# Two-layer hybrid decoder: grouped token mixers and squared-ReLU feed-forward

A Trainium2 kernel in Tile, and a series of changes to it. Each change is traced through the code, then its result is given.

The kernel runs two layers over 512 tokens of width 1024, each with a group of token mixers and a feed-forward block whose down projection uses seven block products per quarter instead of eight. Weights and activations are split into a float32r high part and a remainder, and `three` sums three matmuls into one PSUM bank. Every operation is first recorded by `_Order`, which collects dependencies from the regions read and written; `schedule` then plays a timing model over five engines and `issue` emits the operations in the order it found. SBUF tiles come from tagged rings (37 `u`, 10 `big`, 3 `quad` slots) and the eight PSUM banks from the tags `acc`, `s`, `t` and `pv`. The waits between engines, and for slots, are placed by Tile from the emitted order.

## The inputs

The reference program's inputs, by name, type and shape:

~~~text
x: float32 [1, 512, 1024]
g_mix_norm: float32 [2, 1024]
w_in: float32 [2, 1024, 2724]
b_forget: float32 [2, 4]
g_sgu: float32 [2, 256]
w_spatial: float32 [2, 4, 128, 128]
b_spatial: float32 [2, 4, 128]
g_mla_q: float32 [2, 256]
w_uq: float32 [2, 256, 384]
g_mla_kv: float32 [2, 128]
w_ukv: float32 [2, 128, 512]
g_group_out: float32 [2, 1024]
w_out: float32 [2, 1024, 1024]
g_ffn_norm: float32 [2, 1024]
w_up: float32 [2, 1024, 4096]
w_down: float32 [2, 4096, 1024]
g_final: float32 [1024]
~~~

## The kernel

This version passes the check below. Parts that the changes do not touch are left out, as marked.

~~~python
from contextlib import ExitStack
import numpy as np
import concourse.bacc as bacc
import concourse.bass as bass
import concourse.tile as tile
from concourse import mybir
from concourse._compat import with_exitstack
from concourse.bass_utils import run_bass_kernel_spmd
F32 = mybir.dt.float32
F32R = mybir.dt.float32r
BF16 = mybir.dt.bfloat16
AF = mybir.ActivationFunctionType
ALU = mybir.AluOpType
AX = mybir.AxisListType
PSUM = bass.MemoryType.PSUM
P = 128
T = 512
NCH = T // P
DM = 1024
KD = DM // P
DEPTH = 2
NH = 4
HD = 64
GW = 256
DFF = 4096
EPS = 1e-6
NG2 = 420
ROPE_BASE = 10000.0
QBLK = 8
NU = 37
NW = 5
NBIG = 10
PV = {}
_o = 0
for _n, _w in (("mix", 8), ("ffn", 8), ("grp", 8), ("gq", 2), ("gkv", 1), ("bsp", 4), ("bf", 4)):
    PV[_n] = (_o, _w)
    _o += _w
NPV = _o
CC = {}
# ... lines 40 to 43 left out
NCC = _o
class _Tile:
    def __init__(self, od, pool, tag, bufs, shape, dtype, psum):
        self.pool, self.tag, self.bufs, self.shape, self.dtype, self.psum = pool, tag, bufs, shape, dtype, psum
        self.name = f"{tag}_{len(od.tiles)}"
        self.real = None
        self.left = 0
        self.seq = od.tag_n.setdefault(tag, [0, bufs, []])
        self.writes, self.reads = [], []
        self.held = False
        od.tiles.append(self)
    def view(self):
        n = int(np.prod(self.shape[1:]))
        return _View(self, (), 0, self.shape[0], np.arange(n, dtype=np.int32).reshape(self.shape[1:]), self.dtype)
    def get(self):
        if self.real is None:
            self.real = self.pool.tile(list(self.shape), self.dtype, tag=self.tag, bufs=self.bufs, name=self.name)
        return self.real
class _View:
    def __init__(self, tile, steps, p0, p1, idx, dtype):
        self.tile, self.steps, self.p0, self.p1, self.idx, self.dtype = tile, steps, p0, p1, idx, dtype
    @property
    def shape(self):
        return (self.p1 - self.p0,) + self.idx.shape
    def __getitem__(self, key):
        key = key if isinstance(key, tuple) else (key,)
        p0, p1, _ = key[0].indices(self.p1 - self.p0)
        idx = self.idx[key[1:]] if len(key) > 1 else self.idx
        return _View(self.tile, self.steps + (("i", key),), self.p0 + p0, self.p0 + p1, idx, self.dtype)
    def rearrange(self, pat, **kw):
        rhs = pat.split("->")[1].split()
        lhs = pat.split("->")[0].replace("(", " ( ").replace(")", " ) ").split()
        size, grp, d = dict(kw), None, 0
        for t in lhs[1:]:
            if t == "(":
                grp = []
            elif t == ")":
                n, miss = self.idx.shape[d], None
                for g in grp:
                    if g in size:
                        n //= size[g]
                    else:
                        miss = g
                if miss:
                    size[miss] = n
                grp, d = None, d + 1
            elif grp is not None:
                grp.append(t)
            else:
                size[t] = self.idx.shape[d]
                d += 1
        out, grp = [], None
        for t in pat.split("->")[1].replace("(", " ( ").replace(")", " ) ").split()[1:]:
            if t == "(":
                grp = 1
            elif t == ")":
                out.append(grp)
                grp = None
            elif grp is not None:
                grp *= size[t]
            else:
                out.append(size[t])
        return _View(self.tile, self.steps + (("r", pat, kw),), self.p0, self.p1, self.idx.reshape(out), self.dtype)
    def bitcast(self, dt):
        return _View(self.tile, self.steps + (("c", dt),), self.p0, self.p1, self.idx, dt)
    def to_broadcast(self, shape):
        return _View(self.tile, self.steps + (("b", shape),), self.p0, self.p1, np.broadcast_to(self.idx, shape[1:]), self.dtype)
    def get(self):
        ap = self.tile.get()
        for s in self.steps:
            if s[0] == "i":
                ap = ap[s[1]]
            elif s[0] == "r":
                ap = ap.rearrange(s[1], **s[2])
            elif s[0] == "c":
                ap = ap.bitcast(s[1])
            else:
                ap = ap.to_broadcast(s[1])
        return ap
    def region(self):
        if self.tile.psum:
            return (0, P, 0, 1 << 20)
        return (self.p0, self.p1, int(self.idx.min()), int(self.idx.max()) + 1)
def _meets(a, b):
    return a[0] < b[1] and b[0] < a[1] and a[2] < b[3] and b[2] < a[3]
class _Op:
    __slots__ = ("eng", "call", "cost", "lat", "succ", "npred", "ready", "tiles", "prio", "no", "start", "unit", "alt", "table")
class _Order:
    LAT = {"pe": 200.0, "act": 150.0, "dve": 130.0, "pool": 160.0, "sp": 1900.0}
    def __init__(self, nc):
        self.eng = {"pe": nc.tensor, "act": nc.scalar, "dve": nc.vector, "pool": nc.gpsimd, "sp": nc.sync}
        self.tiles, self.tag_n, self.ops = [], {}, []
        self.prio = 0.0
        self.unit = None
    def proxy(self, name):
        od = self
        class E:
            def __getattr__(self, fn):
                return lambda *a, **k: od.record(name, fn, a, k)
        return E()
    def copy(self, out, src):
        self.either(("dve", "tensor_copy", (out, src), {}), ("act", "copy", (out, src), {}))
    def scale(self, out, src, s):
        self.either(("dve", "tensor_scalar", (out, src, s, None), {"op0": ALU.mult}), ("act", "activation", (out, src, AF.Copy), {"scale": s}))
    def either(self, a, b):
        self.record(*a)
        o = self.ops[-1]
        o.alt = {a[0]: (o.cost, o.call), b[0]: (self.cost(b[0], b[1], b[2][0], [b[2][1]], b[3]), self.caller(*b))}
    def caller(self, eng, fn, args, kw):
        e = self.eng[eng]
        def call():
            g = lambda a: a.get() if isinstance(a, _View) else a
            getattr(e, fn)(*[g(a) for a in args], **{n: g(a) for n, a in kw.items()})
        return call
    def cost(self, eng, fn, out, ins, k):
        n = int(np.prod(out.shape[1:])) if isinstance(out, _View) else 0
        ps = any(v.tile.psum for v in ins)
        if eng == "pe":
            if fn == "transpose":
                return 109.0
            a, b = [v for v in ins if not v.tile.psum][-2:]
            n = int(np.prod(b.shape[1:]))
            if a.dtype == F32:
                return 2.16 * n / 2.4 if a.shape[-1] == HD else max(4 * n / 2.4 + 4, 208.0)
            return max(n / 2.4 + 13.3, 110.0)
        ptr = any(v.shape[1:] == (1,) for v in ins[1:] + [x for x in (k.get("scale"), k.get("bias")) if isinstance(x, _View)])
        if fn == "tensor_tensor_scan":
            return 70.0 + 2.08 * n
        if eng == "dve":
            ni = max([n] + [int(np.prod(v.shape[1:])) for v in ins])
            fast = fn in ("tensor_copy", "tensor_scalar") and not ps and not out.tile.psum
            return 68.0 + (62.0 if ptr and fn != "tensor_tensor" else 0.0) + (0.52 if fast else 1.042) * ni
        if eng == "act":
            return (52.0 if ps else 94.0) + (93.0 if ptr else 0.0) + 0.833 * n + (93.0 if k.get("accum_out") is not None else 0.0)
        if fn == "memset":
            return 100.0 + 0.5 * n
        if k.get("op") == ALU.pow:
            return 300.0 + 165.0 * n
        return 133.0 + 2.13 * n
    def record(self, eng, fn, args, kw):
        outs, ins = [], list(kw.pop("beside", ()))
        for i, a in enumerate(args):
            if isinstance(a, _View):
                (outs if i == 0 else ins).append(a)
        for n, a in kw.items():
            if isinstance(a, _View):
                (outs if n == "accum_out" else ins).append(a)
        o = _Op()
        adds = fn == "dma_start" and "accum_op" in kw
        o.eng = "pool" if adds else "sp" if fn == "dma_start" else eng
        o.no = len(self.ops)
        o.prio, o.unit = self.prio, self.unit
        if fn == "dma_start":
            v = (outs + ins)[0]
            o.cost = 1000.0 if adds else max(400.0, v.shape[0] * np.prod(v.shape[1:]) * 4 / 350.0)
        else:
            o.cost = self.cost(eng, fn, outs[0], ins, kw)
        o.lat = ADD_LAT if adds else self.LAT[o.eng]
        o.succ, o.npred, o.ready, o.start = [], 0, 0.0, None
        o.call = self.caller(eng, fn, args, kw)
        o.alt = None
        o.table = next((n for a, n in ((AF.Exp, "exp"), (AF.Tanh, "exp"), (AF.Ln, "ln")) if a in args), None) if eng == "act" else None
        deps = {}
        def dep(p):
            lat = p.lat
            if p.eng == o.eng == "pe":
                lat = 0.0
            elif o.eng in ("pool", "pe"):
                lat += 70.0
            deps[p.no] = max(deps.get(p.no, 0.0), lat)
        o.tiles = []
        for v, wr in [(x, False) for x in ins] + [(x, True) for x in outs]:
            t, r = v.tile, v.region()
            for p, q in t.writes:
                if p is not o and _meets(r, q):
                    dep(p)
            if wr:
# ... lines 221 to 240 left out
    def schedule(self):
        import heapq
        engs = ["pe", "act", "dve", "pool", "sp"]
        free = dict.fromkeys(engs, 0.0)
        cand = {e: [] for e in engs}
        live = dict.fromkeys(self.tag_n, 0)
        started = [-1]
        ev, order, tick = [], [], [0]
        def push(t, e):
            tick[0] += 1
            heapq.heappush(ev, (t, tick[0], e))
        def add(o):
            for e in o.alt or (o.eng,):
                cand[e].append(o)
                push(max(o.ready, free[e]), e)
        for o in self.ops:
            if o.npred == 0:
                add(o)
        waiting, table, first = {}, None, 1e9
        while ev:
            t, _, e = heapq.heappop(ev)
            if isinstance(e, _Tile):
                live[e.tag] -= 1
                for w in waiting.pop(e.tag, ()):
                    push(t, w)
                continue
            if free[e] > t:
                continue
            best = None
            for o in cand[e]:
                if o.ready > t:
                    continue
                key = o.prio
                if o.unit is not None and e in ("act", "dve"):
                    key = o.no - (URGENT if o.unit <= started[0] + 2 else 0.0)
                if best is not None and key >= best[0]:
                    continue
                ok = True
                for x in o.tiles:
                    if x.held:
                        continue
                    used, bufs, allt = live[x.tag], x.bufs, x.seq
                    if used >= bufs:
                        ok = False
                        waiting.setdefault(x.tag, set()).add(e)
                        break
                    early = x.no - allt[0]
                    if early > AHEAD or early > 0 and bufs - used <= min(RESERVE.get(x.tag, 0), early):
                        ok = False
                        waiting.setdefault(x.tag, set()).add(e)
                        break
                if ok:
# ... lines 293 to 305 left out
            for x in o.tiles:
# ... lines 307 to 311 left out
                while q[0] < len(q[2]) and q[2][q[0]].held:
                    q[0] += 1
                for w in waiting.pop(x.tag, ()):
                    push(t, w)
            if e == "pe":
# ... lines 317 to 327 left out
            for x in o.tiles:
                x.left -= 1
                if x.left == 0:
                    push(end + o.lat, x)
            for s, lat in o.succ:
                s.npred -= 1
                s.ready = max(s.ready, end + lat)
                if s.npred == 0:
                    add(s)
        assert len(order) == len(self.ops)
        self.total = max(free.values())
        return order
    def issue(self):
        for o in self.schedule():
            o.call()
URGENT = 1e9
ADD_LAT = 10000.0
TABLE_LOAD = 1300.0
PE_COLD = 4000.0
RESERVE = {"u": 16, "quad": 3, "big": 12}
AHEAD = 60
@with_exitstack
def hybrid_kernel(ctx: ExitStack, tc: tile.TileContext, xT_d, xt_d, par_d, sgu_d, gf_d, con_d, con2_d, wg2_d, win_d, wmla_d, wout_d, wup_d, wdn_d, out_d):
    nc = tc.nc
    od = _Order(nc)
    V, S, G, PE, Q = (od.proxy(n) for n in ("dve", "act", "pool", "pe", "sp"))
    const = ctx.enter_context(tc.tile_pool(name="const", bufs=1))
    wpool = ctx.enter_context(tc.tile_pool(name="wpool", bufs=1))
    up = ctx.enter_context(tc.tile_pool(name="up", bufs=1))
    sm = ctx.enter_context(tc.tile_pool(name="sm", bufs=1))
    psp = ctx.enter_context(tc.tile_pool(name="psp", bufs=1, space=PSUM))
    ctx.enter_context(tc.manual_schedule())
    def mk(pool, tag, bufs, shape, dt=F32, psum=False):
        return _Tile(od, pool, tag, bufs, shape, dt, psum).view()
    def cst(name, shape, dt=F32):
        return mk(const, name, 1, shape, dt)
    def psum(tag):
        return mk(psp, tag, {"acc": 2, "s": 3, "t": 2, "pv": 1}[tag], (P, T), psum=True)
    def u(dt=F32):
        return mk(up, "u", NU, (P, T), dt)
    def big():
        return mk(wpool, "big", NBIG, (P, 1024))
    def pair(dt=F32):
        t = big()
        t = t if dt == F32 else t.bitcast(dt)
        return t[:, 0:T], t[:, T:2 * T]
    def quad():
        return mk(up, "quad", 3, (P, 13 * P))
    def small(w=16, bufs=24):
        return mk(sm, f"sm{w}", bufs, (P, w))
    class prio:
        def __init__(self, ahead):
            self.ahead = ahead
        def __enter__(self):
            self.old = od.ahead
            od.ahead = self.ahead
        def __exit__(self, *a):
            od.ahead = self.old
    od.ahead = 0.0
    rec = od.record
    def record(*a):
        od.prio = len(od.ops) - od.ahead
        rec(*a)
    od.record = record
    def mm(out, a, b, start, stop, **kw):
        PE.matmul(out, a, b, start=start, stop=stop, **kw)
    def tr(out, a):
        PE.transpose(out, a, ident)
    def three(ps, ah, al, bh, bl, first, last, **kw):
        mm(ps, ah, bh, first, False, **kw)
        mm(ps, ah, bl, False, False, **kw)
        mm(ps, al, bh, False, last, **kw)
    chunk = lambda c: slice(c * P, (c + 1) * P)
    def split(dst_h, dst_l, src):
        S.copy(dst_h, src)
        V.tensor_tensor(dst_l, src, dst_h.bitcast(F32), op=ALU.subtract)
    nunit = [0]
    class Unit:
        def __init__(self, src, n=1024, nsplit=None, first=None, raw=None, by=None):
            k = nsplit or n
            self.no = nunit[0]
            nunit[0] += 1
            od.unit = self.no
            self.raw = raw
            if raw is None:
                self.raw = load(src, n, first, by=by)
            self.h = mk(wpool, "wh", NW, (P, 1024), F32R)
            self.l = mk(wpool, "wl", NW, (P, 1024), F32R)
            for c in ((0, k),) if first is None else ((0, first), (first, k)):
                cs = slice(*c)
                (od.copy if first else S.copy)(self.h[:, cs], self.raw[:, cs])
                V.tensor_tensor(self.l[:, cs], self.raw[:, cs], self.h[:, cs].bitcast(F32), op=ALU.subtract)
            od.unit = None
    def load(src, n=1024, first=None, tile=None, by=None):
        raw = big() if tile is None else tile
        for c in ((0, n),) if first is None else ((0, first), (first, n)):
            (by or Q).dma_start(raw[:, c[0]:c[1]], src[:, c[0]:c[1]])
        return raw
    def weights(ref, n, size=1024):
        return [Unit(ref(i), size) for i in range(n)]
    class using:
        def __init__(self, unit):
            self.no = unit.no
        def __enter__(self):
            od.unit = self.no
        def __exit__(self, *a):
            od.unit = None
    xt = cst("xt", (P, NCH, DM))
    par = cst("par", (P, DEPTH * NPV))
    sgu = cst("sgu", (P, DEPTH * GW))
    con = cst("con", (P, NCC))
    xk = [big() for _ in range(4)]
    xT = lambda k: xk[k // 2][:, k % 2 * T:(k % 2 + 1) * T]
    two = lambda t: t.rearrange("p (k t) -> p k t", k=2)
    Q.dma_start(xT(0), xT_d[:, 0])
    S.dma_start(par, par_d)
    g2w = [Unit(wg2_d[0, 0], 2 * NG2, first=NG2, by=S)]
    Q.dma_start(xT(1), xT_d[:, 1])
    Q.dma_start(two(xk[1]), xT_d[:, 2:4])
    g2w += weights(lambda i: wg2_d[0, i + 1], 1, 2 * NG2)
    Q.dma_start(two(xk[2]), xT_d[:, 4:6])
    g2w += weights(lambda i: wg2_d[0, i + 2], 1, 2 * NG2)
    Q.dma_start(two(xk[3]), xT_d[:, 6:8])
    g2w += weights(lambda i: wg2_d[0, i + 3], 1, 2 * NG2)
    def C(n):
        o, w = CC[n]
        return con[:, o:o + w]
    def later(a, b):
        Q.dma_start(con[:, a:b], con_d[:, a:b])
    def PR(n, l):
        o, w = PV[n]
        return par[:, l * NPV + o:l * NPV + o + w]
    ident, tri = C("ident"), C("tri")
    ones = cst("ones", (P, P))
# ... lines 462 to 473 left out
    G.memset(mwide[:, 0:T - P], 0.0)
    def rsqrt(dst, src, scale, eps):
        n = src.shape[-1]
        ms = small()
        V.tensor_scalar(ms[:, :n], src, scale, eps, op0=ALU.mult, op1=ALU.add)
        G.tensor_tensor(dst, ms[:, :n], mhalf[:, :n], op=ALU.pow)
    def split_gain(src, g, to=None):
        h, lo = to or (u(F32R), u(F32R))
        S.activation(h, src, AF.Copy, scale=g)
        V.scalar_tensor_tensor(lo, src, g, h.bitcast(F32), op0=ALU.mult, op1=ALU.subtract)
        return h, lo
    def tok_rsqrt(acc, n, eps):
        ah, al = u(F32R), u(F32R)
        split(ah, al, acc)
        pt = psum("t")
        mm(pt, onesr, ah, True, False)
        mm(pt, onesr, al, False, True)
        ms, r = small(), small()
        for c in range(NCH):
            V.tensor_tensor_reduce(acc[:, chunk(c)], pt[:, chunk(c)], ident, 1.0 / n, eps, op0=ALU.mult, op1=ALU.add, accum_out=ms[:, c:c + 1])
        G.tensor_tensor(r[:, 0:NCH], ms[:, 0:NCH], mhalf[:, 0:NCH], op=ALU.pow)
        return r
    h4 = lambda t: t.rearrange("p (h d) -> p h d", h=NH)
    def bcast_tok(r):
        rh, rl = mk(sm, "smr", 4, (P, 4), F32R), small()
        V.tensor_copy(rh, r[:, 0:NCH])
        V.tensor_tensor(rl[:, 0:NCH], r[:, 0:NCH], rh.bitcast(F32), op=ALU.subtract)
        dh, dl = u(F32R), u(F32R)
        for d, x in ((dh, rh.bitcast(F32)), (dl, rl)):
            V.tensor_tensor(h4(d), ident[:, None, :].to_broadcast([P, NCH, P]), x[:, 0:NCH, None].to_broadcast([P, NCH, P]), op=ALU.mult)
        pb = psum("t")
        mm(pb, onesr, dh, True, False)
        mm(pb, onesr, dl, False, True)
        return pb
    h8 = lambda t: t.rearrange("p (h d) -> p h d", h=8)
    class Norm:
        def __init__(self, g):
            self.g = g
            self.h, self.l = [None] * KD, [None] * KD
            self.acc = None
        def feed(self, k):
            xk = xT(k)
            self.h[k], self.l[k] = split_gain(xk, self.g[:, k:k + 1])
            first = self.acc is None
            if first:
                self.acc = u()
            sq = self.acc if first else u()
            S.activation(sq, xk, AF.Square)
            if not first:
                (G if k < KD - 2 else V).tensor_tensor(self.acc, self.acc, sq, op=ALU.add)
        def finish(self):
            self.r = tok_rsqrt(self.acc, DM, EPS)
            self.rbc = u()
            V.tensor_copy(self.rbc, bcast_tok(self.r))
    x2 = lambda c, hf: xt[:, c, hf * T:(hf + 1) * T]
    class TokNorm:
        def __init__(self, g):
            self.g = g
            self.h, self.l = [None] * KD, [None] * KD
            self.ss = small(16)
        def feed(self, c, hf):
            S.activation(u(), x2(c, hf), AF.Square, scale=DM ** -0.5, accum_out=self.ss[:, 2 * c + hf:2 * c + hf + 1])
        def turn(self, hf):
            for k in range(4 * hf, 4 * hf + 4):
                tp = psum("t")
                for c in range(NCH):
                    tr(tp[:, chunk(c)], xt[:, c, k * P:(k + 1) * P])
                self.h[k], self.l[k] = split_gain(tp, self.g[:, k:k + 1])
        def mean(self):
            ms = small()
            V.scalar_tensor_tensor(ms[:, 0:NCH], self.ss[:, 0:8:2], EPS, self.ss[:, 1:8:2], op0=ALU.add, op1=ALU.add)
            return ms
        def square(self):
            self.r2 = small()
            V.reciprocal(self.r2[:, 0:NCH], self.mean()[:, 0:NCH])
        def finish(self):
            self.r = small()
            G.tensor_tensor(self.r[:, 0:NCH], self.mean()[:, 0:NCH], mhalf[:, 0:NCH], op=ALU.pow)
            self.rbc = u()
            V.tensor_copy(self.rbc, bcast_tok(self.r))
    def tok_group(us, ncols, nrm, evac, banks):
        kper = KD // len(us)
        step = len(banks)
        for c0 in range(0, NCH, step):
# ... lines 558 to 565 left out
            for i in range(step):
                evac(c0 + i, ps[i])
    def feat_tile(w, ks, evac, m, o0=0, bank="acc"):
        ps = psum(bank)
        nk = len(ks)
        for k in range(nk):
            o = o0 + k * P
            with using(w):
                three(ps, w.h[:, o:o + P], w.l[:, o:o + P], ks[k][0], ks[k][1], k == 0, k == nk - 1)
        evac(m, ps)
    def attention(terms, vtile, grp):
        ys = []
        for pr in range(2):
            pv = psum("pv")
            PTs = []
            for hh in range(2):
                h = 2 * pr + hh
                PT = quad()
# ... lines 584 to 620 left out
    def tok_to_feat(yt, grp):
        out = []
        for m in range(2):
            tp = psum("t")
            for c in range(NCH):
                tr(tp[:, chunk(c)], yt(c)[:, chunk(m)])
            out.append(split_gain(tp, grp[:, m:m + 1]))
        return out
    def std_heads(src, dst, eps):
        st = small(16)
        V.tensor_reduce(st[:, 0:4], h4(src), AX.X, ALU.add)
        V.tensor_scalar(st[:, 4:8], st[:, 0:4], -1.0 / HD, None, op0=ALU.mult)
        V.tensor_tensor(h4(dst), h4(src), st[:, 4:8, None].to_broadcast([P, NH, HD]), op=ALU.add)
        sq = u()
        S.activation(sq[:, 0:256], dst, AF.Square)
        V.tensor_reduce(st[:, 8:12], h4(sq[:, 0:256]), AX.X, ALU.add)
        rsqrt(st[:, 12:16], st[:, 8:12], 1.0 / HD, eps)
        V.tensor_tensor(h4(dst), h4(dst), st[:, 12:16, None].to_broadcast([P, NH, HD]), op=ALU.mult)
    mix = Norm(PR("mix", 0))
    for k in range(KD):
        mix.feed(k)
    half = [slice(0, 64), slice(64, 128)] * 2
    rot = ["acc", "s", "acc", "s", "s"]
    rot2 = ["s", "t", "pv", "t"]
    for l in range(DEPTH):
        grp = PR("grp", l)
        if l:
            g2w = weights(lambda i: wg2_d[l, i], 4, 2 * NG2)
        else:
            later(0, 256)
            Q.dma_start(mwide[:, T - P:T], con2_d)
        mix.finish()
        z2 = [None] * NCH
        f, ssq = small(16), small(16)
        def evac_g2(c, ps):
            z = u()
            S.activation(z[:, :NG2], ps[:, :NG2], AF.Copy, scale=mix.r[:, c:c + 1])
            V.tensor_tensor(f[:, c * 4:c * 4 + 4], z[:, 0:4], PR("bf", l), op=ALU.add)
            sq = u()
            S.activation(sq[:, 0:256], z[:, 4:260], AF.Square, accum_out=ssq[:, c:c + 1])
            S.activation(sq[:, 256:384], z[:, 260:388], AF.Square, accum_out=ssq[:, 4 + c:5 + c])
            z2[c] = z
        tok_group(g2w, NG2, mix, evac_g2, ["acc", "acc", "s", "s"])
        ab, e, lf = small(16), small(16), small(16)
        V.scalar_tensor_tensor(ab, f, -1.0, f, op0=ALU.mult, op1=ALU.max)
        S.activation(e, ab, AF.Exp, scale=-1.0)
        S.activation(e, e, AF.Ln, bias=1.0)
        S.activation(small(16), e, AF.Exp)
        V.scalar_tensor_tensor(lf, f, 0.0, e, op0=ALU.min, op1=ALU.subtract)
        lf3 = lf.rearrange("p (c h) -> p c h", h=NH)
        V.tensor_copy(lfz[:, :, 0:97:32], lf3)
        pc = psum("t")
        for c in range(NCH):
            tr(pc[0:97, chunk(c)], lfz[:, c])
        cum, cumh, cuml = u(), u(F32R), u(F32R)
        V.tensor_tensor_scan(cum[0:97], ones[0:97, 0:1].to_broadcast([97, T]), pc[0:97], 0.0, op0=ALU.mult, op1=ALU.subtract)
        S.copy(cumh[0:97], cum[0:97])
        V.tensor_tensor(cuml[0:97], cum[0:97], cumh[0:97].bitcast(F32), op=ALU.subtract)
        rq, ms = small(16), small(16)
        V.tensor_scalar(ms[:, 0:4], ssq[:, 0:4], 1.0 / 256, EPS, op0=ALU.mult, op1=ALU.add)
        V.tensor_scalar(ms[:, 4:8], ssq[:, 4:8], 1.0 / 128, EPS, op0=ALU.mult, op1=ALU.add)
        G.tensor_tensor(rq[:, 0:8], ms[:, 0:8], mhalf[:, 0:8], op=ALU.pow)
        mq = Unit(wmla_d[l, 0])
        mkv = Unit(wmla_d[l, 1], 1024, 512)
        if l == 0:
            later(CC["cosk"][0], CC["cosb"][0])
            later(CC["tab0"][0], NCC)
        for c in range(NCH):
            z = z2[c]
            V.tensor_scalar(z[:, 4:260], z[:, 4:260], rq[:, c:c + 1], None, op0=ALU.mult)
            V.tensor_scalar(z[:, 260:388], z[:, 260:388], rq[:, 4 + c:5 + c], None, op0=ALU.mult)
        cT = []
        for m in range(3):
            tp = psum("t")
            for c in range(NCH):
                tr(tp[:, chunk(c)], z2[c][:, 4 + m * P:4 + (m + 1) * P])
            cT.append(split_gain(tp, PR("gq", l)[:, m:m + 1] if m < 2 else PR("gkv", l), pair(F32R)))
        k4 = u()
        for c in range(NCH):
            kz = z2[c][:, 388:420]
            ck = C("cosk")[:, c * 32:(c + 1) * 32]
            sk = C("sink")[:, c * 32:(c + 1) * 32]
            m1, m2 = small(32, 4), small(32, 4)
            V.tensor_tensor(m1, kz, ck, op=ALU.mult)
            V.tensor_tensor(m2[:, 0:16], kz[:, 16:32], sk[:, 0:16], op=ALU.mult)
            V.tensor_tensor(m2[:, 16:32], kz[:, 0:16], sk[:, 16:32], op=ALU.mult)
            V.tensor_tensor(k4[:, chunk(c)].rearrange("p (a d) -> p a d", a=4), m1[:, None, :].to_broadcast([P, 4, 32]),
                            m2[:, None, :].to_broadcast([P, 4, 32]), op=ALU.add)
        qD, kD, vD = [], [], []
        for h in range(NH):
            ps = psum("s")
            for k in range(2):
                o = k * 512 + h * P
                three(ps, mq.h[:, o:o + P], mq.l[:, o:o + P], cT[k][0], cT[k][1], k == 0, k == 1)
            q = u()
# ... lines 716 to 720 left out
        for pr in range(2):
            ps = psum("s")
            o = pr * P
            three(ps, mkv.h[:, o:o + P], mkv.l[:, o:o + P], cT[2][0], cT[2][1], True, True)
            k0, k1 = u(), u()
            od.copy(k0[0:64], ps[0:64])
# ... lines 727 to 779 left out
        def evac_v(c, ps):
            S.activation(vCB[c], ps, AF.Copy, scale=mix.r[:, c:c + 1])
# ... lines 782 to 791 left out
        def evac_b(c, ps):
            dr = small(8, 4)
            V.tensor_scalar(dr, C("dec")[:, c * 8:(c + 1) * 8], mix.r[:, c:c + 1], None, op0=ALU.mult)
            z, a, b = u(), qkB[c], u()
            V.tensor_tensor(h8(z), h8(ps), dr[:, :, None].to_broadcast([P, 8, HD]), op=ALU.mult)
            cs = slice(c * HD, (c + 1) * HD)
            V.tensor_tensor(h8(a), h8(z), C("cosb")[:, None, cs].to_broadcast([P, 8, HD]), op=ALU.mult)
            sb = C("sinb")[:, None, cs].to_broadcast([P, 8, HD])
            V.tensor_tensor(h8(b)[:, :, 0:32], h8(z)[:, :, 32:64], sb[:, :, 0:32], op=ALU.mult)
            V.tensor_tensor(h8(b)[:, :, 32:64], h8(z)[:, :, 0:32], sb[:, :, 32:64], op=ALU.mult)
            V.tensor_tensor(a, a, b, op=ALU.add)
        tok_group(weights(lambda i: win_d[l, 4 + i], 4), 512, mix, evac_b, ["acc"])
        gate = [None] * NCH
        def evac_g(c, ps):
            rh = small(8, 4)
            r = mix.r[:, c:c + 1]
            V.tensor_scalar(rh[:, 0:1], r, 0.5, None, op0=ALU.mult)
            gz, th = u(), u()
            S.activation(gz[:, 0:256], ps[:, 0:256], AF.Copy, scale=r)
            S.activation(th[:, 0:256], ps[:, 0:256], AF.Tanh, scale=rh[:, 0:1])
            V.scalar_tensor_tensor(gz[:, 0:256], th[:, 0:256], 1.0, gz[:, 0:256], op0=ALU.add, op1=ALU.mult)
            gate[c] = gz
# ... lines 814 to 859 left out
        def evac_a(c, ps):
            z, w = u(), u()
            r = mix.r[:, c:c + 1]
            S.activation(z, ps, AF.Copy, scale=r)
            S.activation(w, ps, AF.Square, scale=r)
            V.tensor_scalar(w, w, 0.044715, 1.0, op0=ALU.mult, op1=ALU.add)
            V.tensor_tensor(w, w, z, op=ALU.mult)
            S.activation(w, w, AF.Tanh, scale=(2.0 / np.pi) ** 0.5)
            V.scalar_tensor_tensor(z[:, 256:512], w[:, 256:512], 1.0, z[:, 256:512], op0=ALU.add, op1=ALU.mult)
            V.scalar_tensor_tensor(ua[:, c], w[:, 0:256], 1.0, z[:, 0:256], op0=ALU.add, op1=ALU.mult)
            std_heads(z[:, 256:512], w[:, 0:256], 4.0 * EPS)
            V.tensor_tensor(va[:, :, c], h4(w[:, 0:256]), h4(sgu[:, l * GW:(l + 1) * GW]), op=ALU.mult)
# ... lines 872 to 892 left out
        nout = [0]
        def out_group(units, ks, last=False):
            for hf in range(2):
                us = [Unit(wout_d[l, un]) for un in units[hf]]
# ... lines 897 to 919 left out
        def ups(qf):
            X = quarters[qf]
            def part(t):
                kk, g, jj = t // 4, t // 2 % 2, t % 2
                def evac(m, ps):
                    a = u()
                    od.either(("act", "activation", (a, ps, AF.Relu), {}), ("dve", "tensor_scalar", (a, ps, 0.0, None), {"op0": ALU.max}))
                    for hf in range(2):
                        key = f"{hf + 1}{kk + 1}", g
                        if not jj:
                            X[key] = u()
                        dst, a2 = X[key][:, jj * 256:jj * 256 + 256], a[:, hf * 256:hf * 256 + 256]
                        od.either(("act", "activation", (dst, a2, AF.Square), {}), ("dve", "tensor_tensor", (dst, a2, a2), {"op": ALU.mult}))
                feat_tile(Unit(wup_d[l, qf * QBLK + t]), kin, evac, t, bank=rot2[t % 4])
            return [lambda t=t: part(t) for t in range(QBLK)]
        def downs(qf):
            X = quarters[qf]
            W = lambda g, b: wdn_d[l, qf, g, b]
            R, B, E, fed = {}, [None] * 2, [None] * 2, []
            def product(x, raws, bank, first, done):
                xs = []
                for g in range(2):
                    h, lo = u(F32R), u(F32R)
                    split(h, lo, X[x, g])
                    xs.append((h, lo))
                ws = [Unit(None, raw=raws[g]) for g in range(2)]
                for p in range(2):
                    ps = bank(p)
                    for g in range(2):
                        for jj in range(2):
                            o = jj * 256 + p * P
                            w, cs = ws[g], slice(jj * T, (jj + 1) * T)
                            with using(w):
                                three(ps, xs[g][0][:, o:o + P], xs[g][1][:, o:o + P], w.h[:, cs], w.l[:, cs],
                                      first and g == 0 and jj == 0, g == 1 and jj == 1, skip_group_check=True)
                    done(p, ps)
            def bank(banks, tag):
                def get(p):
                    banks[p] = banks[p] or psum(tag)
                    return banks[p]
                return get
            def add(c, hf, ps, done=False):
                V.scalar_tensor_tensor(x2(c, hf), ps, nrm.r2[:, c:c + 1], x2(c, hf), op0=ALU.mult, op1=ALU.add)
                if done and qf == nq - 1:
                    nxt.feed(c, hf)
                    fed.append(c)
                    if fed.count(c) == 2 and fin:
                        finish(c)
            def finish(c):
                ms, r = small(), small()
                gained = [x2(c, 0), u()]
                for hf in range(2):
                    V.tensor_tensor(gained[hf], x2(c, hf), gf[:, hf * T:(hf + 1) * T], op=ALU.mult)
                V.tensor_scalar(ms[:, 0:1], nxt.ss[:, 2 * c:2 * c + 1], nxt.ss[:, 2 * c + 1:2 * c + 2], EPS, op0=ALU.add, op1=ALU.add)
                G.tensor_tensor(r[:, 0:1], ms[:, 0:1], mhalf[:, 0:1], op=ALU.pow)
                V.tensor_scalar(gained[1], gained[1], r[:, 0:1], None, op0=ALU.mult)
                Q.dma_start(out_d[:, c, T:2 * T], gained[1])
                S.activation(gained[0], gained[0], AF.Copy, scale=r[:, 0:1])
                S.dma_start(out_d[:, c, 0:T], gained[0])
            def fetch(name, b, tile=None):
                R[name] = [load(W(g, b), tile=tile and tile()) for g in range(2)]
            def diff(dst, a, b, op=ALU.subtract):
                for g in range(2):
                    V.tensor_tensor(X[dst, g], X[a, g], X[b, g], op=op)
            def plus(name, src):
                for g in range(2):
                    G.dma_start(R[name][g], W(g, src) if isinstance(src, int) else R[src][g], accum_op=ALU.add)
            def negate(name):
                for g in range(2):
                    S.activation(R[name][g], R[name][g], AF.Copy, scale=-1.0)
            def p1():
                fetch("A", 0)
                product("11", R["A"], bank(B, "acc"), True, lambda p, ps: add(p, 0, ps))
                fetch("B", 3)
                negate("B")
                fetch("C", 1, lambda: quad()[:, 0:1024])
                plus("C", "B")
                negate("A")
                plus("A", 1)
            def p2():
                fetch("D", 2)
                product("12", R["D"], lambda p: psum("t"), True, lambda p, ps: add(p, 0, ps, True))
                plus("B", "A")
            def p7():
                for g in range(2):
                    X["S3", g] = u()
                diff("S3", "21", "11")
                diff("21", "21", "22", ALU.add)
                diff("N2", "11", "21")
                product("S3", R["C"], bank(E, "s"), True, lambda p, ps: add(p + 2, 1, ps))
            def p6():
                product("N2", R["B"], bank(B, None), False, lambda p, ps: add(p + 2, 0, ps))
                plus("B", 2)
            def p5():
                product("21", R["A"], bank(B, None), False, lambda p, ps: add(p + 2, 1, ps, True))
            def p4():
                product("22", R["B"], bank(E, None), False, lambda p, ps: add(p + 2, 0, ps, True))
                if qf == nq - 1 and not fin:
                    nxt.turn(0)
            def p3():
                fetch("F", 3)
                diff("12", "12", "N2", ALU.add)
                product("12", R["F"], bank(B, None), False, lambda p, ps: add(p, 1, ps, True))
                if qf == nq - 1 and not fin:
                    nxt.turn(1)
            for g in range(2):
                X["N2", g] = X["11", g]
            return [p1, p2, p7, p6, p5, p4, p3]
        for part in ups(0):
            part()
        for qf in range(nq):
            a, b = downs(qf), ups(qf + 1) if qf + 1 < nq else []
            for i in range(max(len(a), len(b))):
                for part in b[i:i + 1] + a[i:i + 1]:
                    part()
        mix = nxt
    od.issue()
CAHEAD = 0.0
WARM = 5
# ... lines 1039 to 1041 left out
    def put(n, a):
        o, w = CC[n]
        con[:, o:o + w] = a.reshape(P, w)
# ... lines 1045 to 1048 left out
    def ang(half):
        inv = np.power(ROPE_BASE, -np.arange(half) / half).astype(f)
        a = (pos[:, None] * inv[None, :]).astype(np.float64)
        return np.cos(a), np.sin(a)
# ... lines 1053 to 1082 left out
    def units(w, kper):
        K, n = w.shape
        return w.reshape(K // (P * kper), kper, P, n).transpose(0, 2, 1, 3).reshape(-1, P, kper * n)
# ... lines 1086 to 1116 left out
def kernel(**inputs):
    arrays = _layout(inputs)
    nc = bacc.Bacc("TRN2", target_bir_lowering=False, num_devices=1)
    args = [nc.dram_tensor(n, a.shape, mybir.dt.from_np(a.dtype), kind="ExternalInput").ap() for n, a in arrays.items()]
    args.append(nc.dram_tensor("out", (P, NCH, DM), F32, kind="ExternalOutput").ap())
    with tile.TileContext(nc) as tc:
        hybrid_kernel(tc, *args)
    r = run_bass_kernel_spmd(nc, [arrays], core_ids=[0])
    o = r.results[0]["out"]
    return np.ascontiguousarray(o.transpose(1, 0, 2).reshape(T, DM))[None]
~~~

## The check

Each version is built for the chip and then run in the instruction-level simulator with its race detector on. The run must end, and the outputs must be finite and agree with the reference within bounds. A version can fail by a data race (a PSUM bank conflict among them), a semaphore race, a deadlock, NaN or inf, wrong values, a read of memory that it has not written, or a refusal by the build. The simulator fills memory that was never written with NaN and refuses most reads of bytes that still belong to an earlier tile. Tile gives a tile its slot at its first write; tiles of one tag take their slots in the order in which the code first writes them, while other ready work may be reordered; a deadlock over slots is found when the kernel is built.

## Change 1, to the kernel above

~~~diff
--- before.py
+++ after.py
@@ -195,10 +195,10 @@
         o.prio, o.unit = self.prio, self.unit
         if fn == "dma_start":
             v = (outs + ins)[0]
-            o.cost = 1000.0 if adds else max(400.0, v.shape[0] * np.prod(v.shape[1:]) * 4 / 350.0)
+            o.cost = max(400.0, v.shape[0] * np.prod(v.shape[1:]) * 4 / 350.0)
         else:
             o.cost = self.cost(eng, fn, outs[0], ins, kw)
-        o.lat = ADD_LAT if adds else self.LAT[o.eng]
+        o.lat = self.LAT[o.eng]
         o.succ, o.npred, o.ready, o.start = [], 0, 0.0, None
         o.call = self.caller(eng, fn, args, kw)
         o.alt = None
~~~

The change drops the separate cost of 1000.0 and the latency `ADD_LAT` for accumulating DMAs, so that `record` gives them the ordinary transfer cost and the latency of their engine. Two things are to be checked: whether every read of an `R` tile after `plus` is ordered by tracked dependencies and not by `ADD_LAT`, and whether the order from `schedule` lets every `big` and `quad` tile get its slot.

`plus` issues a `G.dma_start` with `accum_op=ALU.add`, and `record` puts its argument 0, the `R` tile, into `outs`, so the DMA is a writer of that tile. A later `Unit` reads the tile through `raw`, and `for p, q in t.writes:` with `dep(p)` makes that read a successor. `schedule` adds a successor only at `s.npred == 0`, so `o.call()` issues it after the DMA under any latency. Tile tracks the same write and read and waits on the DMA's completion semaphore, which the Trainium skill's DMA page gives as the proof that data has landed. The 10000.0 was a time in the model only.

A first write is refused while `used >= bufs`, and `live` falls only after `x.left == 0`, when every operation on the old tile is already in the order. Slot waits thus point backwards. `RESERVE` (12 for 10 `big`, 3 for 3 `quad`) lets a tile `early` places ahead start only with more than `early` slots free. In recorded order `downs` holds at most A, B and D, six `big`, and two `quad`. These tests read neither `cost` nor `lat`.

Verdict: it passes the check.

Result: the version passed the check.

## Change 2, on top of change 1

~~~diff
--- before.py
+++ after.py
@@ -189,8 +189,7 @@
             if isinstance(a, _View):
                 (outs if n == "accum_out" else ins).append(a)
         o = _Op()
-        adds = fn == "dma_start" and "accum_op" in kw
-        o.eng = "pool" if adds else "sp" if fn == "dma_start" else eng
+        o.eng = "sp" if fn == "dma_start" else eng
         o.no = len(self.ops)
         o.prio, o.unit = self.prio, self.unit
         if fn == "dma_start":
@@ -341,7 +340,6 @@
         for o in self.schedule():
             o.call()
 URGENT = 1e9
-ADD_LAT = 10000.0
 TABLE_LOAD = 1300.0
 PE_COLD = 4000.0
 RESERVE = {"u": 16, "quad": 3, "big": 12}
@@ -935,7 +933,7 @@
         def downs(qf):
             X = quarters[qf]
             W = lambda g, b: wdn_d[l, qf, g, b]
-            R, B, E, fed = {}, [None] * 2, [None] * 2, []
+            R, B, E = {}, [None] * 2, [None] * 2
             def product(x, raws, bank, first, done):
                 xs = []
                 for g in range(2):
@@ -962,8 +960,7 @@
                 V.scalar_tensor_tensor(x2(c, hf), ps, nrm.r2[:, c:c + 1], x2(c, hf), op0=ALU.mult, op1=ALU.add)
                 if done and qf == nq - 1:
                     nxt.feed(c, hf)
-                    fed.append(c)
-                    if fed.count(c) == 2 and fin:
+                    if hf + 1 == 2 and fin:
                         finish(c)
             def finish(c):
                 ms, r = small(), small()
@@ -976,55 +973,48 @@
                 Q.dma_start(out_d[:, c, T:2 * T], gained[1])
                 S.activation(gained[0], gained[0], AF.Copy, scale=r[:, 0:1])
                 S.dma_start(out_d[:, c, 0:T], gained[0])
-            def fetch(name, b, tile=None):
-                R[name] = [load(W(g, b), tile=tile and tile()) for g in range(2)]
+            def fetch(*blocks):
+                for b in blocks:
+                    R[b] = [load(W(g, b), tile=quad()[:, 0:1024] if b == 1 else None) for g in range(2)]
             def diff(dst, a, b, op=ALU.subtract):
                 for g in range(2):
-                    V.tensor_tensor(X[dst, g], X[a, g], X[b, g], op=op)
-            def plus(name, src):
-                for g in range(2):
-                    G.dma_start(R[name][g], W(g, src) if isinstance(src, int) else R[src][g], accum_op=ALU.add)
-            def negate(name):
-                for g in range(2):
-                    S.activation(R[name][g], R[name][g], AF.Copy, scale=-1.0)
+                    V.tensor_tensor(dst(g), a(g), b(g), op=op)
+            Xv = lambda k: lambda g: X[k, g]
+            Rv = lambda k: lambda g: R[k][g]
             def p1():
-                fetch("A", 0)
-                product("11", R["A"], bank(B, "acc"), True, lambda p, ps: add(p, 0, ps))
-                fetch("B", 3)
-                negate("B")
-                fetch("C", 1, lambda: quad()[:, 0:1024])
-                plus("C", "B")
-                negate("A")
-                plus("A", 1)
+                fetch(0)
+                product("11", R[0], bank(B, "acc"), True, lambda p, ps: add(p, 0, ps))
             def p2():
-                fetch("D", 2)
-                product("12", R["D"], lambda p: psum("t"), True, lambda p, ps: add(p, 0, ps, True))
-                plus("B", "A")
-            def p7():
+                fetch(2)
+                product("12", R[2], lambda p: psum("t"), True, lambda p, ps: add(p, 0, ps, True))
+            def p6():
+                fetch(1, 3)
                 for g in range(2):
                     X["S3", g] = u()
-                diff("S3", "21", "11")
-                diff("21", "21", "22", ALU.add)
-                diff("N2", "11", "21")
-                product("S3", R["C"], bank(E, "s"), True, lambda p, ps: add(p + 2, 1, ps))
-            def p6():
-                product("N2", R["B"], bank(B, None), False, lambda p, ps: add(p + 2, 0, ps))
-                plus("B", 2)
-            def p5():
-                product("21", R["A"], bank(B, None), False, lambda p, ps: add(p + 2, 1, ps, True))
+                diff(Xv("S3"), Xv("11"), Xv("21"))
+                diff(Rv(1), Rv(1), Rv(0))
+                diff(Rv(3), Rv(3), Rv(1))
+                diff(Xv("21"), Xv("21"), Xv("22"), ALU.add)
+                diff(Xv("11"), Xv("21"), Xv("11"))
+                product("11", R[3], bank(B, None), False, lambda p, ps: add(p + 2, 0, ps))
+            def p7():
+                diff(Rv(0), Rv(3), Rv(0))
+                product("S3", R[0], bank(E, "s"), True, lambda p, ps: add(p + 2, 1, ps))
             def p4():
-                product("22", R["B"], bank(E, None), False, lambda p, ps: add(p + 2, 0, ps, True))
+                fetch(2)
+                diff(Rv(2), Rv(2), Rv(3))
+                product("22", R[2], bank(E, None), False, lambda p, ps: add(p + 2, 0, ps, True))
                 if qf == nq - 1 and not fin:
                     nxt.turn(0)
+            def p5():
+                product("21", R[1], bank(B, None), False, lambda p, ps: add(p + 2, 1, ps, True))
             def p3():
-                fetch("F", 3)
-                diff("12", "12", "N2", ALU.add)
-                product("12", R["F"], bank(B, None), False, lambda p, ps: add(p, 1, ps, True))
+                fetch(3)
+                diff(Xv("12"), Xv("12"), Xv("11"))
+                product("12", R[3], bank(B, None), False, lambda p, ps: add(p, 1, ps, True))
                 if qf == nq - 1 and not fin:
                     nxt.turn(1)
-            for g in range(2):
-                X["N2", g] = X["11", g]
-            return [p1, p2, p7, p6, p5, p4, p3]
+            return [p1, p2, p6, p7, p4, p5, p3]
         for part in ups(0):
             part()
         for qf in range(nq):
~~~

The change replaces the accumulating DMAs and `negate` in `downs` by Vector subtractions on the fetched blocks, reorders the seven products, and calls `finish` when `hf` is 1. Two things are to be checked: whether the in-place `diff` results in `X` and `R` and the sums in `B` and `E` give all four output blocks, and whether each `c` has both halves final and fed when `finish(c)` runs.

Blocks 0, 1, 2, 3 are W11, W12, W21, W22. `p1` puts X11·W11 in `B`, and `p2` adds X12·W21, which completes C11. `p6` forms S3 = X11−X21, T1 = W12−W11 in `R[1]`, T2 = W22−T1 in `R[3]`, S1 = X21+X22 in X21 and S2 = S1−X11 in X11, then adds S2·T2 to `B`. `p7` makes `R[0]` T2−W11 = W22−W12 after `p6` has read it, and starts `E` with S3 times that. `p4` adds X22·(W21−T2) to `E`, `p5` adds S1·T1 to `B`, and `p3` adds (X12−S2)·W22.

C21 takes `B` after `p6` and `E` after `p4`, which reduces to X21·W11+X22·W21. C22 takes `E` after `p7` and `B` after `p5`. C12 is the last `B`, X11·W12+X12·W22. The whole-bank `region` orders each read before the next matmul.

The calls of `add` with `done` true come in the order `p2`, `p4`, `p5`, `p3`: `hf` 0 for c = 0, 1, then for c = 2, 3, and `hf` 1 for c = 2, 3, then for c = 0, 1. At `hf` 1 both `ss` columns are recorded and no later `add` touches that `c`.

Verdict: it passes the check.

Result: the version passed the check.

## Change 3, on top of change 2

~~~diff
--- before.py
+++ after.py
@@ -342,7 +342,7 @@
 URGENT = 1e9
 TABLE_LOAD = 1300.0
 PE_COLD = 4000.0
-RESERVE = {"u": 16, "quad": 3, "big": 12}
+RESERVE = {"u": 16, "quad": 3, "big": 12, "sm8": 4}
 AHEAD = 60
 @with_exitstack
 def hybrid_kernel(ctx: ExitStack, tc: tile.TileContext, xT_d, xt_d, par_d, sgu_d, gf_d, con_d, con2_d, wg2_d, win_d, wmla_d, wout_d, wup_d, wdn_d, out_d):
@@ -401,14 +401,14 @@
         V.tensor_tensor(dst_l, src, dst_h.bitcast(F32), op=ALU.subtract)
     nunit = [0]
     class Unit:
-        def __init__(self, src, n=1024, nsplit=None, first=None, raw=None, by=None):
+        def __init__(self, src, n=1024, nsplit=None, first=None, raw=None):
             k = nsplit or n
             self.no = nunit[0]
             nunit[0] += 1
             od.unit = self.no
             self.raw = raw
             if raw is None:
-                self.raw = load(src, n, first, by=by)
+                self.raw = load(src, n, first)
             self.h = mk(wpool, "wh", NW, (P, 1024), F32R)
             self.l = mk(wpool, "wl", NW, (P, 1024), F32R)
             for c in ((0, k),) if first is None else ((0, first), (first, k)):
@@ -416,10 +416,10 @@
                 (od.copy if first else S.copy)(self.h[:, cs], self.raw[:, cs])
                 V.tensor_tensor(self.l[:, cs], self.raw[:, cs], self.h[:, cs].bitcast(F32), op=ALU.subtract)
             od.unit = None
-    def load(src, n=1024, first=None, tile=None, by=None):
+    def load(src, n=1024, first=None, tile=None):
         raw = big() if tile is None else tile
         for c in ((0, n),) if first is None else ((0, first), (first, n)):
-            (by or Q).dma_start(raw[:, c[0]:c[1]], src[:, c[0]:c[1]])
+            Q.dma_start(raw[:, c[0]:c[1]], src[:, c[0]:c[1]])
         return raw
     def weights(ref, n, size=1024):
         return [Unit(ref(i), size) for i in range(n)]
@@ -437,9 +437,9 @@
     xk = [big() for _ in range(4)]
     xT = lambda k: xk[k // 2][:, k % 2 * T:(k % 2 + 1) * T]
     two = lambda t: t.rearrange("p (k t) -> p k t", k=2)
+    S.dma_start(par, par_d)
     Q.dma_start(xT(0), xT_d[:, 0])
-    S.dma_start(par, par_d)
-    g2w = [Unit(wg2_d[0, 0], 2 * NG2, first=NG2, by=S)]
+    g2w = [Unit(wg2_d[0, 0], 2 * NG2, first=NG2)]
     Q.dma_start(xT(1), xT_d[:, 1])
     Q.dma_start(two(xk[1]), xT_d[:, 2:4])
     g2w += weights(lambda i: wg2_d[0, i + 1], 1, 2 * NG2)
@@ -518,7 +518,7 @@
             sq = self.acc if first else u()
             S.activation(sq, xk, AF.Square)
             if not first:
-                (G if k < KD - 2 else V).tensor_tensor(self.acc, self.acc, sq, op=ALU.add)
+                V.tensor_tensor(self.acc, self.acc, sq, op=ALU.add)
         def finish(self):
             self.r = tok_rsqrt(self.acc, DM, EPS)
             self.rbc = u()
@@ -675,9 +675,14 @@
         S.copy(cumh[0:97], cum[0:97])
         V.tensor_tensor(cuml[0:97], cum[0:97], cumh[0:97].bitcast(F32), op=ALU.subtract)
         rq, ms = small(16), small(16)
-        V.tensor_scalar(ms[:, 0:4], ssq[:, 0:4], 1.0 / 256, EPS, op0=ALU.mult, op1=ALU.add)
-        V.tensor_scalar(ms[:, 4:8], ssq[:, 4:8], 1.0 / 128, EPS, op0=ALU.mult, op1=ALU.add)
+        r2 = small()
+        V.tensor_tensor(r2[:, 0:4], mix.r[:, 0:4], mix.r[:, 0:4], op=ALU.mult)
+        V.scalar_tensor_tensor(ms[:, 0:4], ssq[:, 0:4], 1.0 / 256, r2[:, 0:4], op0=ALU.mult, op1=ALU.mult)
+        V.scalar_tensor_tensor(ms[:, 4:8], ssq[:, 4:8], 1.0 / 128, r2[:, 0:4], op0=ALU.mult, op1=ALU.mult)
+        V.tensor_scalar(ms[:, 0:8], ms[:, 0:8], EPS, None, op0=ALU.add)
         G.tensor_tensor(rq[:, 0:8], ms[:, 0:8], mhalf[:, 0:8], op=ALU.pow)
+        for o in (0, 4):
+            V.tensor_tensor(rq[:, o:o + 4], rq[:, o:o + 4], mix.r[:, 0:4], op=ALU.mult)
         mq = Unit(wmla_d[l, 0])
         mkv = Unit(wmla_d[l, 1], 1024, 512)
         if l == 0:
@@ -699,9 +704,10 @@
             ck = C("cosk")[:, c * 32:(c + 1) * 32]
             sk = C("sink")[:, c * 32:(c + 1) * 32]
             m1, m2 = small(32, 4), small(32, 4)
-            V.tensor_tensor(m1, kz, ck, op=ALU.mult)
-            V.tensor_tensor(m2[:, 0:16], kz[:, 16:32], sk[:, 0:16], op=ALU.mult)
-            V.tensor_tensor(m2[:, 16:32], kz[:, 0:16], sk[:, 16:32], op=ALU.mult)
+            rc = mix.r[:, c:c + 1]
+            V.scalar_tensor_tensor(m1, kz, rc, ck, op0=ALU.mult, op1=ALU.mult)
+            V.scalar_tensor_tensor(m2[:, 0:16], kz[:, 16:32], rc, sk[:, 0:16], op0=ALU.mult, op1=ALU.mult)
+            V.scalar_tensor_tensor(m2[:, 16:32], kz[:, 0:16], rc, sk[:, 16:32], op0=ALU.mult, op1=ALU.mult)
             V.tensor_tensor(k4[:, chunk(c)].rearrange("p (a d) -> p a d", a=4), m1[:, None, :].to_broadcast([P, 4, 32]),
                             m2[:, None, :].to_broadcast([P, 4, 32]), op=ALU.add)
         qD, kD, vD = [], [], []
~~~

The change moves startup loads to `Q`, puts the `Norm.feed` sums on Vector, adds an `sm8` reserve, and applies `mix.r` in computing `rq` and in the `kz` products. Two things are to be checked: whether `z` as `evac_g2` writes it leaves `mix.r` to be applied exactly once in `rq`, `m1` and `m2`, and whether the `sm8` reserve lets every `small(8, 4)` tile get a slot.

`evac_g2` still writes `z[:, :NG2]` with `scale=mix.r[:, c:c + 1]`. With y the matmul sum and r that factor, all 420 columns hold r·y, and `ssq` sums r²·y². The new `ms` is therefore r⁴·mean(y²) + EPS, and `rq` is its inverse root times r. In z times `rq` the surplus r cancels except in the share of EPS, 1e-6; that is a second, far smaller fault.

Columns 388 to 419 pass through no such normaliser. `kz` is already r·y, and `m1` and both halves of `m2` multiply it by `rc` again. `k4` holds the rotation of r²·y where the version it starts from held that of r·y. As r is each token's own inverse root mean square, each token's shared key columns are off by that token's own r.

`small(8, 4)` has 4 slots. With the reserve, a tile 1, 2 or 3 places ahead needs 2, 3 or 4 free slots, and the next tile in order needs one, so every tile still gets a slot. The run ends normally, and the wrong key columns give wrong output values.

Verdict: it gives wrong values.

Result: the version gave wrong values.

~~~text
output 0 (1, 512, 1024): relative error 7.977e-02 (under 2e-2 is asked for); farthest at (0, 370, 850): -0.2604975700378418 for 5.513861656188965
~~~

## Change 4, on top of change 2

~~~diff
--- before.py
+++ after.py
@@ -342,7 +342,7 @@
 URGENT = 1e9
 TABLE_LOAD = 1300.0
 PE_COLD = 4000.0
-RESERVE = {"u": 16, "quad": 3, "big": 12}
+RESERVE = {"u": 16, "quad": 3, "big": 12, "sm8": 4}
 AHEAD = 60
 @with_exitstack
 def hybrid_kernel(ctx: ExitStack, tc: tile.TileContext, xT_d, xt_d, par_d, sgu_d, gf_d, con_d, con2_d, wg2_d, win_d, wmla_d, wout_d, wup_d, wdn_d, out_d):
@@ -401,14 +401,14 @@
         V.tensor_tensor(dst_l, src, dst_h.bitcast(F32), op=ALU.subtract)
     nunit = [0]
     class Unit:
-        def __init__(self, src, n=1024, nsplit=None, first=None, raw=None, by=None):
+        def __init__(self, src, n=1024, nsplit=None, first=None, raw=None):
             k = nsplit or n
             self.no = nunit[0]
             nunit[0] += 1
             od.unit = self.no
             self.raw = raw
             if raw is None:
-                self.raw = load(src, n, first, by=by)
+                self.raw = load(src, n, first)
             self.h = mk(wpool, "wh", NW, (P, 1024), F32R)
             self.l = mk(wpool, "wl", NW, (P, 1024), F32R)
             for c in ((0, k),) if first is None else ((0, first), (first, k)):
@@ -416,10 +416,10 @@
                 (od.copy if first else S.copy)(self.h[:, cs], self.raw[:, cs])
                 V.tensor_tensor(self.l[:, cs], self.raw[:, cs], self.h[:, cs].bitcast(F32), op=ALU.subtract)
             od.unit = None
-    def load(src, n=1024, first=None, tile=None, by=None):
+    def load(src, n=1024, first=None, tile=None):
         raw = big() if tile is None else tile
         for c in ((0, n),) if first is None else ((0, first), (first, n)):
-            (by or Q).dma_start(raw[:, c[0]:c[1]], src[:, c[0]:c[1]])
+            Q.dma_start(raw[:, c[0]:c[1]], src[:, c[0]:c[1]])
         return raw
     def weights(ref, n, size=1024):
         return [Unit(ref(i), size) for i in range(n)]
@@ -437,9 +437,9 @@
     xk = [big() for _ in range(4)]
     xT = lambda k: xk[k // 2][:, k % 2 * T:(k % 2 + 1) * T]
     two = lambda t: t.rearrange("p (k t) -> p k t", k=2)
+    S.dma_start(par, par_d)
     Q.dma_start(xT(0), xT_d[:, 0])
-    S.dma_start(par, par_d)
-    g2w = [Unit(wg2_d[0, 0], 2 * NG2, first=NG2, by=S)]
+    g2w = [Unit(wg2_d[0, 0], 2 * NG2, first=NG2)]
     Q.dma_start(xT(1), xT_d[:, 1])
     Q.dma_start(two(xk[1]), xT_d[:, 2:4])
     g2w += weights(lambda i: wg2_d[0, i + 1], 1, 2 * NG2)
@@ -518,7 +518,7 @@
             sq = self.acc if first else u()
             S.activation(sq, xk, AF.Square)
             if not first:
-                (G if k < KD - 2 else V).tensor_tensor(self.acc, self.acc, sq, op=ALU.add)
+                V.tensor_tensor(self.acc, self.acc, sq, op=ALU.add)
         def finish(self):
             self.r = tok_rsqrt(self.acc, DM, EPS)
             self.rbc = u()
@@ -652,8 +652,8 @@
         f, ssq = small(16), small(16)
         def evac_g2(c, ps):
             z = u()
-            S.activation(z[:, :NG2], ps[:, :NG2], AF.Copy, scale=mix.r[:, c:c + 1])
-            V.tensor_tensor(f[:, c * 4:c * 4 + 4], z[:, 0:4], PR("bf", l), op=ALU.add)
+            od.copy(z[:, :NG2], ps[:, :NG2])
+            V.scalar_tensor_tensor(f[:, c * 4:c * 4 + 4], z[:, 0:4], mix.r[:, c:c + 1], PR("bf", l), op0=ALU.mult, op1=ALU.add)
             sq = u()
             S.activation(sq[:, 0:256], z[:, 4:260], AF.Square, accum_out=ssq[:, c:c + 1])
             S.activation(sq[:, 256:384], z[:, 260:388], AF.Square, accum_out=ssq[:, 4 + c:5 + c])
@@ -675,9 +675,14 @@
         S.copy(cumh[0:97], cum[0:97])
         V.tensor_tensor(cuml[0:97], cum[0:97], cumh[0:97].bitcast(F32), op=ALU.subtract)
         rq, ms = small(16), small(16)
-        V.tensor_scalar(ms[:, 0:4], ssq[:, 0:4], 1.0 / 256, EPS, op0=ALU.mult, op1=ALU.add)
-        V.tensor_scalar(ms[:, 4:8], ssq[:, 4:8], 1.0 / 128, EPS, op0=ALU.mult, op1=ALU.add)
+        r2 = small()
+        V.tensor_tensor(r2[:, 0:4], mix.r[:, 0:4], mix.r[:, 0:4], op=ALU.mult)
+        V.scalar_tensor_tensor(ms[:, 0:4], ssq[:, 0:4], 1.0 / 256, r2[:, 0:4], op0=ALU.mult, op1=ALU.mult)
+        V.scalar_tensor_tensor(ms[:, 4:8], ssq[:, 4:8], 1.0 / 128, r2[:, 0:4], op0=ALU.mult, op1=ALU.mult)
+        V.tensor_scalar(ms[:, 0:8], ms[:, 0:8], EPS, None, op0=ALU.add)
         G.tensor_tensor(rq[:, 0:8], ms[:, 0:8], mhalf[:, 0:8], op=ALU.pow)
+        for o in (0, 4):
+            V.tensor_tensor(rq[:, o:o + 4], rq[:, o:o + 4], mix.r[:, 0:4], op=ALU.mult)
         mq = Unit(wmla_d[l, 0])
         mkv = Unit(wmla_d[l, 1], 1024, 512)
         if l == 0:
~~~

The change has `evac_g2` store `z` without `mix.r`, applies that factor in `f` and `rq`, moves startup loads to `Q` and the `Norm.feed` sums to Vector, and adds an `sm8` reserve. Two things are to be checked: whether every reader of `z2`, including the `kz` columns behind `k4`, gets `mix.r` exactly once, and whether `ms` and `rq` reproduce the former normalisation from the unscaled `ssq`.

`evac_g2` now fills `z[:, :NG2]` with `od.copy`, so its 420 columns hold the bare matmul sum y. Columns 0 to 3 go into `f` through `scalar_tensor_tensor` with `mix.r[:, c:c + 1]`, once. Columns 4 to 259 and 260 to 387 are later multiplied in place by `rq`. Columns 388 to 419 are read as `kz = z2[c][:, 388:420]`; `m1` multiplies them by `ck` and `m2` by `sk`, and the sum goes to `k4`. No factor of `mix.r` stands in those three products, and neither `tensor_scalar` on `z` reaches past column 387.

For the normaliser, `ssq` sums y². `ms` becomes `ssq` over 256 or 128 times r², plus EPS, which is the former mean of (r·y)² plus EPS. `rq` is its inverse root times r, for columns 0 to 3 and 4 to 7 alike, so y times `rq` equals the former value. This place holds.

The fault is thus in `k4`: it holds the rotation of y where the version it starts from held that of r·y. Each token's shared key columns lack that token's own factor r, and the output values are wrong.

Verdict: it gives wrong values.

Result: the version gave wrong values.

~~~text
output 0 (1, 512, 1024): relative error 1.814e-01 (under 2e-2 is asked for); farthest at (0, 386, 850): -9.2073974609375 for -16.849576950073242
~~~
